# A change to a kernel

A Trainium2 kernel in raw Bass. Each change is traced through the code before it is run; then its result is given, and at the end why.

## The inputs

From the reference program:

~~~python
D_MODEL = 1024
BATCH = 1
SEQ = 128
DEPTH = 2
DEC_BATCH = 1
DEC_SEQ = 256
PAST_LEN = 128
GRID_W = 64
N_HEADS = 8
N_KV_HEADS = 2
HEAD_DIM = 64
GQA_GROUP = N_HEADS // N_KV_HEADS
AXIS_ROPE_DIM = HEAD_DIM // 2
ROPE_THETA = 10000.0
Q_BLOCK = 128
ATT_Q = N_HEADS * HEAD_DIM
ATT_KV = N_KV_HEADS * HEAD_DIM
CONV_CH = 512
CONV_K = 31
FOURIER_GROUPS = 4
FOURIER_GROUP_CH = 128
FOURIER_CH = FOURIER_GROUPS * FOURIER_GROUP_CH
SGU_GROUPS = 4
SGU_GROUP_CH = 128
SGU_CH = SGU_GROUPS * SGU_GROUP_CH
CHUNK = 128
FFN_DIM = 2816
N_SUBLAYERS = 3
N_MOD = 3 * N_SUBLAYERS
EVEN_IN = ATT_Q + 2 * ATT_KV + 2 * CONV_CH
EVEN_OUT = ATT_Q + CONV_CH
ODD_IN = FOURIER_CH + 2 * SGU_CH
ODD_OUT = FOURIER_CH + SGU_CH
N_EVEN = (DEPTH + 1) // 2
N_ODD = DEPTH // 2
RMS_EPS = 1e-6
LN_EPS = 1e-5
kernel_name = 'hybrid_diffusion_prefix_trunk_step'
_drawn_inputs = setup_inputs
def setup_inputs(seed: int = 0) -> dict:
    key = jax.random.key(seed)
    ks = jax.random.split(key, 25)
    def nrm(k, shape, s):
        return jax.random.normal(k, shape, jnp.float32) * s
    return {
        'x_prompt': nrm(ks[0], (BATCH, SEQ, D_MODEL), 1.0),
        'x_sample': nrm(ks[1], (DEC_BATCH, DEC_SEQ, D_MODEL), 1.0),
        'cache_k': nrm(ks[2], (DEC_BATCH, N_EVEN, PAST_LEN, N_KV_HEADS, HEAD_DIM), 1.0),
        'cache_v': nrm(ks[3], (DEC_BATCH, N_EVEN, PAST_LEN, N_KV_HEADS, HEAD_DIM), 1.0),
        'c': nrm(ks[4], (DEC_BATCH, D_MODEL), 1.0),
        'c_ctx': nrm(ks[5], (D_MODEL,), 1.0),
        'w_mod': nrm(ks[6], (DEPTH, D_MODEL, N_MOD * D_MODEL), 0.3 * D_MODEL ** -0.5),
        'b_mod': nrm(ks[7], (DEPTH, N_MOD * D_MODEL), 0.01),
        'norm_g': 1.0 + nrm(ks[8], (DEPTH, N_SUBLAYERS, D_MODEL), 0.05),
        'ffn_w_in': nrm(ks[9], (DEPTH, 2, D_MODEL, 2 * FFN_DIM), D_MODEL ** -0.5),
        'ffn_w_out': nrm(ks[10], (DEPTH, 2, FFN_DIM, D_MODEL), FFN_DIM ** -0.5),
        'ev_w_in': nrm(ks[11], (N_EVEN, D_MODEL, EVEN_IN), D_MODEL ** -0.5),
        'ev_w_out': nrm(ks[12], (N_EVEN, EVEN_OUT, D_MODEL), EVEN_OUT ** -0.5),
        'q_norm_g': 1.0 + nrm(ks[13], (N_EVEN, HEAD_DIM), 0.05),
        'k_norm_g': 1.0 + nrm(ks[14], (N_EVEN, HEAD_DIM), 0.05),
        'conv_w': nrm(ks[15], (N_EVEN, CONV_K, CONV_CH), CONV_K ** -0.5),
        'conv_b': nrm(ks[16], (N_EVEN, CONV_CH), 0.01),
        'conv_norm_g': 1.0 + nrm(ks[17], (N_EVEN, CONV_CH), 0.05),
        'conv_norm_b': nrm(ks[18], (N_EVEN, CONV_CH), 0.01),
        'od_w_in': nrm(ks[19], (N_ODD, D_MODEL, ODD_IN), D_MODEL ** -0.5),
        'od_w_out': nrm(ks[20], (N_ODD, ODD_OUT, D_MODEL), ODD_OUT ** -0.5),
        'sgu_norm_g': 1.0 + nrm(ks[21], (N_ODD, SGU_CH), 0.05),
        'sgu_norm_b': nrm(ks[22], (N_ODD, SGU_CH), 0.01),
        'sgu_w': nrm(ks[23], (N_ODD, SGU_GROUPS, CHUNK, CHUNK), CHUNK ** -0.5),
        'sgu_b': 1.0 + nrm(ks[24], (N_ODD, SGU_GROUPS, CHUNK), 0.01),
    }
def setup_inputs(seed=0):
    import zlib
    import numpy as np
    out = dict(_drawn_inputs(seed))
    spreads = {}
    factors = {'cache_k': 8.0,
     'cache_v': 8.0,
     'b_mod': 3.836,
     'q_norm_g': 8.0,
     'conv_b': 8.0,
     'conv_norm_g': 8.0,
     'conv_norm_b': 8.0,
     'sgu_norm_g': 8.0,
     'sgu_norm_b': 8.0,
     'sgu_b': 8.0}
    for name, (base, spread) in spreads.items():
        noise = np.random.default_rng([zlib.crc32(name.encode()), seed]).standard_normal(out[name].shape)
        drawn = base * np.exp(spread * noise) if base else spread * noise
        out[name] = __import__('jax').numpy.asarray(drawn.astype(out[name].dtype))
    for name, factor in factors.items():
        out[name] = (out[name] * factor).astype(out[name].dtype)
    return out
~~~

## The kernel

This version passes the check below. Parts that the changes do not touch are left out, as marked.

~~~python
from contextlib import ExitStack
import numpy as np
import concourse.bass as bass
import concourse.mybir as mybir
FP32 = mybir.dt.float32
F32R = mybir.dt.float32r
ALU = mybir.AluOpType
ACT = mybir.ActivationFunctionType
AX = mybir.AxisListType
P = 128
D_MODEL, CTX, LAT, PAST = 1024, 128, 256, 128
TOK = CTX + LAT
TT = TOK // P
SEGS = [(0, 0, CTX), (1, CTX, TOK)]
KT = D_MODEL // P
FFN = 2816
FT = FFN // P
HEADS, KV_HEADS, HD = 8, 2, 64
QT = HEADS * HD // P
GRID_W, THETA = 64, 10000.0
CONV_CH, CONV_K = 512, 31
CT = CONV_CH // P
PADW = CONV_K // 2
PAD_AT = [PADW, 2 * PADW + CTX]
PAD_N = 3 * PADW + TOK
CONV_N = PAD_N - (CONV_K - 1)
CONV_AT = [0, CTX + PADW]
N_MOD = 9
N_SUB = 6
MODT = N_MOD * KT
RMS_EPS, LN_EPS = 1e-6, 1e-5
EARLY_TAPS = 3
POOL_TILES, TAP_BUFS = [0, 3], 2
DVE_TILES = [1, 2]
RING = 4
MRING = 3
TRING = 3
STEP_TILES = [1, 2, 1, 2]
UNIT = 2048
HALF = UNIT // 2
FFN_OUT_UNITS = FT // 2
FFN_UNITS = FT + FFN_OUT_UNITS
M0_UNITS, M1_UNITS = 11, 10
_sizes = [FFN_UNITS, M0_UNITS, FFN_UNITS, FFN_UNITS, M1_UNITS, FFN_UNITS]
UNIT0 = [sum(_sizes[:i]) for i in range(6)]
UNITS = sum(_sizes)
PAIR = 2 * P
PAIR_TILES = 2
LOOPS = (FT - 2) // RING
FIRST_TILES = KT * PAIR_TILES
MOD_TILES = 2 * MODT - FIRST_TILES
TILES_BEFORE = {0: TRING, 2: 0, 3: 0, 5: 2}
TILE_LOOPS = {0: LOOPS, 2: LOOPS, 3: LOOPS, 5: 1}
TILES_OUT = {0: [2] * 7 + [1, 0, 0], 2: [1, 1] + [0] * 8, 3: [2] * 5 + [0] * 5, 5: [0] * 10}
TILE0, _t = {}, 0
for _s in (0, 2, 3, 5):
    TILE0[_s] = _t
    _t += TILES_BEFORE[_s] + sum(STEP_TILES) * TILE_LOOPS[_s] + sum(TILES_OUT[_s])
assert _t == MOD_TILES and len(STEP_TILES) == RING and sum(STEP_TILES) % TRING == 0
LAYER_PAIRS = MODT // PAIR_TILES
FFN_OF = {0: (0, 0), 2: (0, 1), 3: (1, 0), 5: (1, 1)}
COND_ROWS = 32
A_BMOD, A_NORM_G, A_ROWS = 0, MODT, MODT + N_SUB * KT
B_BMOD, B_CONV_B = 0, MODT
B_CN_G, B_CN_B, B_SN_G, B_SN_B = (B_CONV_B + CT * i for i in range(1, 5))
B_QG = B_CONV_B + 5 * CT
B_KG, B_ROWS = B_QG + 1, B_QG + 2
R_SWAP, R_COS, R_SIN, R_N = 0, P, P + LAT, P + 2 * LAT
F_CH, F_LAT, F_CTX, F_N = 0, 2 * P, 2 * P + 4 * LAT, 2 * P + 4 * LAT + 2 * P
def shape_constants():
    ident = np.eye(P, dtype=np.float32)
# ... lines 72 to 74 left out
    half = HD // 2
# ... lines 76 to 78 left out
    sin = np.repeat(np.sin(ang), 2, axis=1).T * np.tile([-1.0, 1.0], half)[:, None]
    rope = np.concatenate([swap, np.tile(cos, (2, 1)), np.tile(sin, (2, 1))], axis=1)
    def dft(n):
        a = 2 * np.pi * (np.outer(np.arange(n), np.arange(n)) % n) / n
        return np.cos(a), np.sin(a)
# ... lines 84 to 87 left out
    return (ident, np.ascontiguousarray(rope, dtype=np.float32), np.ascontiguousarray(fourier, dtype=np.float32))
def weight_units(ffn_w_in, ffn_w_out, ev_w_in, ev_w_out, od_w_in, od_w_out):
    units = np.empty((UNITS, P, 2, HALF), np.float32)
    def column_tiles(u, w, tiles):
        for h, t in enumerate(tiles):
            units[u, :, h] = w[:, t * P:(t + 1) * P].reshape(KT, P, P).transpose(1, 0, 2).reshape(P, HALF)
    def out_block(u, w, kt0, d0):
        for h in range(2):
            block = w[(kt0 + 2 * h) * P:(kt0 + 2 * h + 2) * P, d0 * P:(d0 + 4) * P]
            units[u, :, h] = block.reshape(2, P, 4 * P).transpose(1, 0, 2).reshape(P, HALF)
    for s in (0, 2, 3, 5):
        layer, which = FFN_OF[s]
# ... lines 100 to 105 left out
    tiles = [(a0, a0 + CT), (a0 + 1, a0 + CT + 1), (4, 5), (0, 1), (2, 3), (a0 + 2, a0 + CT + 2), (a0 + 3, a0 + CT + 3)]
# ... lines 107 to 115 left out
def modulation_pairs(w_mod):
    w = w_mod[0, :, 0:2 * D_MODEL].reshape(KT, P, 2, KT, P).transpose(3, 1, 0, 2, 4)
    return np.ascontiguousarray(w, dtype=np.float32).reshape(KT, P, UNIT)
def columns(*vectors):
    return np.ascontiguousarray(np.concatenate([np.asarray(v, np.float32).reshape(-1, P) for v in vectors]).T)
def modulation_rows(w_mod):
    w = w_mod.transpose(0, 2, 1).reshape(2 * MODT, P, D_MODEL)[FIRST_TILES:]
    return np.ascontiguousarray(w, dtype=np.float32)
def build(nc, cache_k, cache_v, c, c_ctx, sgu_w, sgu_b, k_ident, k_rope, k_fourier, w_units, w_pairs, w_rows,
          x_cols, cond_cols, cols_a, cols_b, conv_cols, y_cols, new_cache_k, new_cache_v):
    ctx = ExitStack()
    with ctx:
        def sb(name, shape, dt=FP32, stack=ctx):
            return stack.enter_context(nc.sbuf_tensor(name, shape, dt))
        def sem(name):
            return ctx.enter_context(nc.semaphore(name))
# ... lines 132 to 134 left out
        w_lo = sb("w_lo", [P, RING, UNIT], F32R)
        w_hi = sb("w_hi", [P, RING, UNIT], F32R)
        m_raw = sb("m_raw", [P, MRING, UNIT])
        x = sb("x", [P, KT, TOK])
        a_hi = sb("a_hi", [P, KT, TOK], F32R)
        a_lo = sb("a_lo", [P, KT, TOK], F32R)
        ident = sb("ident", [P, P])
        ones = sb("ones", [P, P])
# ... lines 143 to 164 left out
        n_sq = sb("n_sq", [P, KT, TOK], stack=r)
        n_diag = sb("n_diag", [P, TT, P], stack=r)
        n_acc = sb("n_acc", [P, TOK], stack=r)
# ... lines 168 to 207 left out
        ps = ctx.enter_context(nc.psum_tensor("ps", [P, 8, 512], FP32))
        raw_in = [sem(f"raw_in{i}") for i in range(RING)]
        hi_done = sem("hi_done")
        lo_done = sem("lo_done")
        unit_done = sem("unit_done")
        pair_in = [sem(f"pair_in{k}") for k in range(KT)]
        mod_used = sem("mod_used")
        tile_in = [sem(f"tile_in{i}") for i in range(TRING)]
        half_used, tile_used = sem("half_used"), sem("tile_used")
        rows_in, silu_rows = sem("rows_in"), sem("silu_rows")
        part_copied = sem("part_copied")
        cols_done = sem("cols_done")
        first_mods = sem("first_mods")
        const_in, cond_in, x_in = sem("const_in"), sem("cond_in"), sem("x_in")
        vectors_in = sem("vectors_in")
        setup = sem("setup")
        pick_ready = sem("pick_ready")
        cond_ready = sem("cond_ready")
        x_ready = sem("x_ready")
        y_done = sem("y_done")
        sq_done, stat_done, ms_done, root_done, diag_done, bc_done = (
            sem(n) for n in ("sq_done", "stat_done", "ms_done", "root_done", "diag_done", "bc_done"))
        full_done, a_hi_done, a_ready = sem("full_done"), sem("a_hi_done"), sem("a_ready")
# ... lines 231 to 256 left out
        def slot(u):
            return u % RING
        def probs(m):
            return e_sig if m % 2 else prob
        def conv_sum():
            return rot[:].rearrange("p a b -> p (a b)")[:, 0:CONV_N]
        def mod_rows(b):
            return m_raw[:, b // 2, b % 2 * D_MODEL:(b % 2 + 1) * D_MODEL]
        def cond_row(cnd):
            return mod_rows(TRING + cnd)
        def row_products():
            return mod_rows(TRING + 2)
        def first_pair(k):
            return m_raw[:, k, :] if k < MRING else p_raw[:, k - MRING, :]
        @block.sync
        def _(sp):
            def load_unit(u, i=0):
                sp.wait_ge(unit_done, u + 1 + RING * i)
                sp.dma_start(w_raw[:, slot(u), :].unsqueeze(1),
                             w_units[bass.ds(u + i * RING, 1)].rearrange("u p n -> p u n")).then_inc(raw_in[slot(u)], 16)
            def load_pair(k):
                sp.dma_start(first_pair(k), w_pairs[k]).then_inc(pair_in[k], 16)
            def load_tile(n, i=0):
                if n >= TRING:
                    sp.wait_ge(tile_used, n - TRING + 1 + sum(STEP_TILES) * i)
                sp.dma_start(mod_rows(n % TRING).unsqueeze(1),
                             w_rows[bass.ds(n + sum(STEP_TILES) * i, 1)].rearrange("t p n -> p t n")
                             ).then_inc(tile_in[n % TRING], 16)
            def load_ffn(s):
                u0, n = UNIT0[s], TILE0[s]
                if s == 0:
                    load_pair(0)
                    load_unit(u0)
                    load_unit(u0 + 1)
                    for k in range(1, KT):
                        load_pair(k)
                    load_unit(u0 + 2)
                    for dst, src in ((vec_b[:], cols_b), (conv_wt[:], conv_cols)):
                        sp.dma_start(dst, src).then_inc(vectors_in, 16)
                    sp.wait_ge(mod_used, MRING)
                    for cnd, src in enumerate((c_ctx.unsqueeze(0), c)):
                        sp.dma_start(cond_row(cnd), src.to_broadcast([P, D_MODEL])).then_inc(rows_in, 16)
                else:
                    load_unit(u0)
                    load_unit(u0 + 1)
                    load_unit(u0 + 2)
                for _ in range(TILES_BEFORE[s]):
                    load_tile(n)
                    n += 1
                done = 0
                for rounds, with_tiles in ((TILE_LOOPS[s], True), (LOOPS - TILE_LOOPS[s], False)):
                    if rounds:
                        with sp.Fori(0, rounds) as i:
                            for b in range(RING):
                                load_unit(u0 + 3 + RING * done + b, i)
                                if with_tiles:
                                    for t in range(STEP_TILES[b]):
                                        load_tile(n + sum(STEP_TILES[:b]) + t, i)
                        done += rounds
                n += sum(STEP_TILES) * TILE_LOOPS[s]
                for j, tiles in enumerate(TILES_OUT[s]):
                    load_unit(u0 + FT + 1 + j)
                    for _ in range(tiles):
                        load_tile(n)
                        n += 1
            sp.dma_start(cond_raw[:], cond_cols).then_inc(cond_in, 16)
            sp.dma_start(ident[:], k_ident).then_inc(const_in, 16)
            sp.dma_start(vec_a[:], cols_a).then_inc(vectors_in, 16)
            sp.dma_start(x[:], x_cols).then_inc(x_in, 16)
            load_ffn(0)
            u = UNIT0[1]
            for n in range(5):
                load_unit(u + n)
            sp.wait_ge(a_ready, 2 * KT)
            sp.wait_ge(unit_done, RING + UNIT0[1])
            for dst, src in ((rope[:], k_rope), (ck_nat[:], cache_k[0, 0].rearrange("t g d -> t (g d)")),
                             (v_nat[:, TT, :], cache_v[0, 0].rearrange("t g d -> t (g d)"))):
                sp.dma_start(dst, src).then_inc(e_in, 16)
            for n in range(5, M0_UNITS):
                load_unit(u + n)
# ... lines 337 to 339 left out
            for j in range(M1_UNITS):
                load_unit(u + j)
                if j == 3:
                    sp.wait_ge(a_ready, 5 * KT)
                    sp.wait_ge(unit_done, RING + u)
                    for dst, src in ((fourier[:], k_fourier), (ws_nat[:], sgu_w[0].rearrange("g p q -> p g q"))):
                        sp.dma_start(dst, src).then_inc(o_in, 16)
                    for g in range(CT):
                        sp.dma_start(bs[:, g, :], sgu_b[0, g:g + 1, :].to_broadcast([P, P])).then_inc(o_in, 16)
            load_ffn(5)
            for d in range(KT):
                sp.wait_ge(x_ready, KT * N_SUB + d + 1)
                sp.dma_start(y_cols[:, d, :], x[:, d, :]).then_inc(out_done, 16)
            sp.wait_ge(out_done, 16 * KT)
            sp.wait_ge(cache_out, 32)
        @block.gpsimd
        def _(pool):
            nc.gpsimd.memset(cond[:], 0.0).then_inc(setup, 1)
            nc.gpsimd.memset(ones[:], 1.0).then_inc(setup, 1)
            nc.gpsimd.memset(ones_mean[:], 1.0 / CONV_CH).then_inc(setup, 1)
            def add_squares(n):
                for d in range(1, ADDED):
                    pool.wait_ge(sq_done, KT * n + d + 1)
                    if n > 1 or d > 1:
                        pool.wait_ge(acc_done, (ADDED - 1) * (n - 1) + d - 1)
                    first = n_sq[:, 0, :] if d == 1 else n_acc[:]
                    nc.gpsimd.tensor_tensor(n_acc[:], first, n_sq[:, d, :], ALU.add).then_inc(acc_done, 1)
# ... lines 367 to 384 left out
            def add_channel_squares(m, sq):
                for j in range(1, CT):
                    pool.wait_ge(ln_sq, CT * m + j + 1)
                    if m or j > 1:
                        pool.wait_ge(ln_added, (CT - 1) * m + j - 1)
                    nc.gpsimd.tensor_tensor(sq[:, 0, :], sq[:, 0, :], sq[:, j, :], ALU.add).then_inc(ln_added, 1)
# ... lines 391 to 406 left out
        def _(act):
# ... lines 408 to 413 left out
            def split(u, i=0):
                act.wait_ge(raw_in[slot(u)], 16 * (u // RING + 1) + 16 * i)
                act.wait_ge(unit_done, u + 1 + RING * i)
                nc.scalar.activation(w_hi[:, slot(u), :], w_raw[:, slot(u), :], ACT.Copy).then_inc(hi_done, 1)
            def preload(n, func):
                nc.scalar.activation(warm[:, n:n + 1], ones[:, 0:1], func)
            def norm_stats(n):
                preload(n, ACT.Sqrt)
                for d in range(KT):
                    act.wait_ge(x_ready, KT * n + d + 1)
                    nc.scalar.activation(n_sq[:, d, :], x[:, d, :], ACT.Square).then_inc(sq_done, 1)
                act.wait_ge(ms_done, n + 1)
                nc.scalar.activation(stat[:, 4:4 + TT], stat[:, 0:TT], ACT.Sqrt).then_inc(root_done, 1)
            def norm(n, d0=0, d1=KT):
                for d in range(d0, d1):
                    for cnd, lo, hi in SEGS:
                        act.wait_ge(full_done, 2 * (KT * n + d) + cnd + 1)
                        nc.scalar.activation(a_hi[:, d, lo:hi], n_full[:, d, lo:hi], ACT.Identity,
                                             bias=m_shift[:, n, d, cnd:cnd + 1]).then_inc(a_hi_done, 1)
            def ffn(s):
                u0, f = UNIT0[s], FFN_AT[s]
                def step(t, b, i):
                    if u0 + t:
                        split(u0 + t + 2, i)
                    act.wait_ge(unit_done, RING + u0 + t + 1 + RING * i)
                    act.wait_ge(h_ready, FT * f + t + 1 + RING * i)
                    nc.scalar.activation(glu[:, 0, :], ps[:, 2 * b, 0:TOK], ACT.Silu).then_inc(silu_done, 1)
                    act.wait_ge(prod_done, RING + FT * f + t + 1 + RING * i)
                    nc.scalar.activation(h_hi[:, bass.ds(t + RING * i, 1), :], glu[:],
                                         ACT.Copy).then_inc(h_hi_done, 1)
                step(0, 0, 0)
                step(1, 1, 0)
                with act.Fori(0, LOOPS) as i:
                    for b in range(RING):
                        step(2 + b, (2 + b) % RING, i)
                split(u0 + FT + 2)
                ahead = min(FFN_UNITS - FT - 2, UNITS - (u0 + FT + 3))
                with act.Fori(0, ahead // RING) as i:
                    for b in range(RING):
                        split(u0 + FT + 3 + b, i)
                for b in range(ahead // RING * RING, ahead):
                    split(u0 + FT + 3 + b)
                if s < 5:
                    split(u0 + FFN_UNITS + 1)
            norm_stats(0)
            split(0)
            norm(0, 0, 1)
            split(1)
            norm(0, 1, KT)
            split(2)
            act.wait_ge(rows_in, 32)
            for cnd in range(2):
                nc.scalar.activation(cond_row(cnd), cond_row(cnd), ACT.Silu).then_inc(silu_rows, 1)
            ffn(0)
            norm_stats(1)
            norm(1)
            u = UNIT0[1]
            def sigmoid(n, j):
                act.wait_ge(unit_done, RING + u + n + 1)
                if j >= 2:
                    act.wait_ge(glu_done, j - 1)
                nc.scalar.activation(e_sig[:, j % 2, :], ps[:, GLU_BANK[j] + 1, 0:TOK], ACT.Sigmoid).then_inc(sig_done, 1)
# ... lines 476 to 494 left out
            for n in range(2, 5):
                split(u + n + 2)
                tap_products(0, 6 * n - 8, 6 * n - 2)
                act.wait_ge(unit_done, RING + u + n + 1)
                for h in range(2):
                    m = 2 * (n - 2) + h
# ... lines 501 to 527 left out
            def mix_high(j):
                nc.scalar.activation(a_hi[:, j, :], ps[:, j % 2, 0:TOK], ACT.Copy).then_inc(mix_hi, 1)
# ... lines 530 to 563 left out
            def layer_norm_root(m, src):
                for j in range(CT):
                    act.wait_ge(ln_xc, CT * m + j + 1)
                    nc.scalar.activation(qk_sq[:, j, :] if m == 0 else o_sq[:, j, :], src[:, j, :],
                                         ACT.Square).then_inc(ln_sq, 1)
                act.wait_ge(ln_ms, m + 1)
                nc.scalar.activation(stat_row[:, 0:TT], stat[:, 0:TT], ACT.Sqrt).then_inc(ln_root, 1)
# ... lines 571 to 624 left out
            for g in range(CT):
                act.wait_ge(o_bias, g + 1)
                nc.scalar.activation(a_hi[:, CT + g, :], o_sq[:, g, :], ACT.Copy).then_inc(mix_hi, 1)
            split(u + 9)
            split(u + 10)
# ... lines 630 to 634 left out
        def _(dve):
            self_n = [0]
            def mark(ins):
                ins.then_inc(dve_self, 1)
                self_n[0] += 1
                return self_n[0]
            def split(u, i=0):
                dve.wait_ge(hi_done, u + 1 + RING * i)
                nc.vector.tensor_tensor(w_lo[:, slot(u), :], w_raw[:, slot(u), :], w_hi[:, slot(u), :].bitcast(FP32),
                                        ALU.subtract).then_inc(lo_done, 1)
            def part_copy(k):
                dve.wait_ge(mod_used, k + 1)
                if k >= 2:
                    dve.wait_ge(cols_done, k - 1)
                nc.vector.tensor_copy(mod_part[:, k % 2, :], ps[:, SUM_BANK[k % 2], 0:PAIR]).then_inc(part_copied, 1)
            def first_modulation(k):
                dve.wait_ge(cols_done, k + 1)
                nc.vector.tensor_scalar(m_shift[:, 0, k, :], ps[:, 7, 0:2], vec_a[:, A_BMOD + k:A_BMOD + k + 1], None, ALU.add)
                nc.vector.tensor_scalar(m_scale[:, 0, k, :], ps[:, 7, 2:4], scale_bias[:, k:k + 1],
                                        vec_a[:, A_NORM_G + k:A_NORM_G + k + 1], ALU.add, ALU.mult).then_inc(first_mods, 1)
            def mod_tile(n, i=0):
                step = sum(STEP_TILES)
                dve.wait_ge(tile_in[n % TRING], 16 * (n // TRING + 1) + 16 * (step // TRING) * i)
                if n:
                    dve.wait_ge(half_used, n + step * i)
                for cnd, out, done in ((0, row_products(), half_used), (1, mod_rows(n % TRING), tile_used)):
                    nc.vector.scalar_tensor_tensor(
                        out, mod_rows(n % TRING), 1.0, cond_row(cnd), ALU.mult, ALU.mult,
                        accum_out=mod_cols[:, bass.ds(FIRST_TILES + n + step * i, 1), cnd]).then_inc(done, 1)
            def mod_ready(tiles):
                dve.wait_ge(tile_used, tiles - FIRST_TILES)
            def bias(s, which):
                layer, m = s // 3, 3 * (s % 3) + which
                v, base = (vec_a, A_BMOD) if layer == 0 else (vec_b, B_BMOD)
                return v[:, base + m * KT:base + (m + 1) * KT].unsqueeze(2).to_broadcast([P, KT, 2])
            def raw_mod(s, which):
                t = (s // 3) * MODT + (3 * (s % 3) + which) * KT
                return mod_cols[:, t:t + KT, :]
            def modulation_in(s):
                mod_ready((3 * s + 2) * KT)
                mark(nc.vector.tensor_tensor(m_shift[:, s], raw_mod(s, 0), bias(s, 0), ALU.add))
                dve.wait_ge(dve_self, mark(nc.vector.tensor_tensor(m_scale[:, s], raw_mod(s, 1), bias(s, 1), ALU.add)))
                g = vec_a[:, A_NORM_G + s * KT:A_NORM_G + (s + 1) * KT].unsqueeze(2).to_broadcast([P, KT, 2])
                dve.wait_ge(dve_self, mark(nc.vector.scalar_tensor_tensor(
                    m_scale[:, s], m_scale[:, s], 1.0, g, ALU.add, ALU.mult)))
            def modulation_gate(s):
                mod_ready(3 * (s + 1) * KT)
                n = mark(nc.vector.tensor_tensor(m_gate[:, s], raw_mod(s, 2), bias(s, 2), ALU.add))
                dve.wait_ge(dve_self, n)
                if s % 3 != 1:
                    dve.wait_ge(dve_self, mark(nc.vector.tensor_scalar(m_gate[:, s], m_gate[:, s], 0.5, None, ALU.mult)))
            def residual(s, d):
                for cnd, lo, hi in SEGS:
                    ins = nc.vector.scalar_tensor_tensor(x[:, d, lo:hi], ps[:, d, lo:hi], m_gate[:, s, d, cnd:cnd + 1],
                                                         x[:, d, lo:hi], ALU.mult, ALU.add)
                ins.then_inc(x_ready, 1)
            def norm_stats(n):
                dve.wait_ge(stat_done, n + 1)
                nc.vector.tensor_scalar(stat[:, 0:TT], ps[:, 0, 0:TT], 1.0 / D_MODEL, RMS_EPS,
                                        ALU.mult, ALU.add).then_inc(ms_done, 1)
                dve.wait_ge(root_done, n + 1)
                dve.wait_ge(dve_self, mark(nc.vector.reciprocal(stat[:, 8:8 + TT], stat[:, 4:4 + TT])))
                nc.vector.tensor_tensor(n_diag[:], ident[:].unsqueeze(1).to_broadcast([P, TT, P]),
                                        stat[:, 8:8 + TT].unsqueeze(2).to_broadcast([P, TT, P]), ALU.mult).then_inc(diag_done, 1)
            def scaled(n, d):
                for cnd, lo, hi in SEGS:
                    nc.vector.scalar_tensor_tensor(n_full[:, d, lo:hi], ps[:, BC_BANK[n], lo:hi],
                                                   m_scale[:, n, d, cnd:cnd + 1], x[:, d, lo:hi],
                                                   ALU.mult, ALU.mult).then_inc(full_done, 1)
            def low(n, d):
                for cnd, lo, hi in SEGS:
                    dve.wait_ge(a_hi_done, 2 * (KT * n + d) + cnd + 1)
                    ins = nc.vector.scalar_tensor_tensor(a_lo[:, d, lo:hi], n_full[:, d, lo:hi],
                                                         m_shift[:, n, d, cnd:cnd + 1],
                                                         a_hi[:, d, lo:hi].bitcast(FP32), ALU.add, ALU.subtract)
                ins.then_inc(a_ready, 1)
            def norm(n):
                dve.wait_ge(bc_done, n + 1)
                for d in range(KT + 1):
                    if d < KT:
                        scaled(n, d)
                    if d >= 1:
                        low(n, d - 1)
            def ffn(s):
                u0, f, n = UNIT0[s], FFN_AT[s], TILE0[s]
                def step(t, b, i, tiles):
                    if u0 + t:
                        split(u0 + t + 2, i)
                    dve.wait_ge(silu_done, FT * f + t + 1 + RING * i)
                    nc.vector.tensor_tensor(glu[:, 0, :], glu[:, 0, :], ps[:, 2 * b + 1, 0:TOK],
                                            ALU.mult).then_inc(prod_done, 1)
                    dve.wait_ge(h_hi_done, FT * f + t + 1 + RING * i)
                    nc.vector.tensor_tensor(h_lo[:, bass.ds(t + RING * i, 1), :], glu[:],
                                            h_hi[:, bass.ds(t + RING * i, 1), :].bitcast(FP32),
                                            ALU.subtract).then_inc(h_ready, 1)
                    for tile in tiles:
                        mod_tile(tile, i)
                step(0, 0, 0, [])
                if s == 0:
                    dve.wait_ge(silu_rows, 2)
                step(1, 1, 0, range(n, n + TILES_BEFORE[s]))
                n += TILES_BEFORE[s]
                done = 0
                for rounds, with_tiles in ((TILE_LOOPS[s], True), (LOOPS - TILE_LOOPS[s], False)):
                    if rounds:
                        with dve.Fori(0, rounds) as i:
                            for b in range(RING):
                                at = n + sum(STEP_TILES[:b])
                                step(2 + RING * done + b, (2 + b) % RING, i, range(at, at + STEP_TILES[b] * with_tiles))
                        done += rounds
                n += sum(STEP_TILES) * TILE_LOOPS[s]
                for j, tiles in enumerate(TILES_OUT[s]):
                    if u0 + FT + 2 + j < UNITS:
                        split(u0 + FT + 2 + j)
                    for _ in range(tiles):
                        mod_tile(n)
                        n += 1
                if s < 5:
                    split(u0 + FFN_UNITS + 1)
                modulation_gate(s)
                if s < 5:
                    modulation_in(s + 1)
                for d in range(KT):
                    if d < KT - 1:
                        dve.wait_ge(y_done, (KT - 1) * f + M_Y[s] + d + 1)
                    else:
                        dve.wait_ge(unit_done, RING + u0 + FFN_UNITS)
                    residual(s, d)
            dve.sem_inc(lo_done, RING)
            dve.sem_inc(prod_done, RING)
            dve.sem_inc(h_ready, 1)
            dve.wait_ge(const_in, 16)
            nc.vector.tensor_reduce(mod_pick[:], ident[:].rearrange("p (a b) -> p b a", a=4)[:, 0:2, :], axis=AX.X,
                                    op=ALU.add).then_inc(pick_ready, 1)
            dve.wait_ge(x_in, 16)
            dve.sem_inc(x_ready, KT)
            dve.wait_ge(vectors_in, 16)
            dve.wait_ge(dve_self, mark(nc.vector.tensor_scalar(
                scale_bias[:], vec_a[:, A_BMOD + KT:A_BMOD + 2 * KT], 1.0, None, ALU.add)))
            part_copy(0)
            first_modulation(0)
            norm_stats(0)
            split(0)
            dve.wait_ge(bc_done, 1)
            dve.wait_ge(first_mods, 1)
            scaled(0, 0)
            low(0, 0)
            part_copy(1)
            first_modulation(1)
            split(1)
            for k in range(1, KT):
                dve.wait_ge(first_mods, k + 1)
                scaled(0, k)
                if k + 1 < KT:
                    part_copy(k + 1)
                low(0, k)
                if k + 1 < KT:
                    first_modulation(k + 1)
            split(2)
            dve.wait_ge(vectors_in, 48)
# ... lines 795 to 812 left out
            def glu_mul(j):
                dve.wait_ge(sig_done, j + 1)
                dve.wait_ge(e_zero, 1)
                for sgm, lo, hi in SEGS:
                    ins = nc.vector.tensor_tensor(padded[:, j, PAD_AT[sgm]:PAD_AT[sgm] + hi - lo],
                                                  e_sig[:, j % 2, lo:hi], ps[:, GLU_BANK[j], lo:hi], ALU.mult)
                ins.then_inc(glu_done, 1)
# ... lines 820 to 831 left out
            NS = 2 * TT * (QT + 1)
# ... lines 833 to 861 left out
            def attention(m):
                width = CTX if m % TT == 0 else LAT + PAST
                at = slice(2 * m, 2 * m + 2)
                bank = SCORE_BANK[m % 2]
                dve.wait_ge(score_done, m + 1)
                a = mark(nc.vector.tensor_reduce(smax[:, at], ps[:, bank:bank + 2, 0:width], axis=AX.X, op=ALU.max))
                dve.wait_ge(dve_self, a)
                nc.vector.tensor_scalar(smaxn[:, at], smax[:, at], -(HD ** -0.5), None, ALU.mult).then_inc(max_done, 1)
            def normalize(m):
                width = CTX if m % TT == 0 else LAT + PAST
                dve.wait_ge(exp_done, m + 1)
                dve.wait_ge(dve_self, mark(nc.vector.reciprocal(srec[:, 2 * m:2 * m + 2], ssum[:, 2 * m:2 * m + 2])))
                for h in range(2):
                    buf = probs(m)[:, h, 0:width]
                    ins = nc.vector.tensor_scalar(buf, buf, srec[:, 2 * m + h:2 * m + h + 1], None, ALU.mult)
                ins.then_inc(prob_done, 1)
            def mix_low(j, src):
                dve.wait_ge(mix_hi, j + 1)
                nc.vector.tensor_tensor(a_lo[:, j, :], src, a_hi[:, j, :].bitcast(FP32), ALU.subtract).then_inc(mix_ready, 1)
# ... lines 881 to 902 left out
            def layer_norm(m, src, dst, sq, at):
                dve.wait_ge(ln_mean_done, m + 1)
                for j in range(CT):
                    for sgm, lo, hi in SEGS:
                        ins = nc.vector.tensor_tensor(dst[:, j, lo:hi], src[:, j, at[sgm]:at[sgm] + hi - lo],
                                                      ps[:, 4, lo:hi], ALU.subtract)
                    ins.then_inc(ln_xc, 1)
            def layer_norm_scale(m, bank, diag):
                dve.wait_ge(ln_stat, m + 1)
                nc.vector.tensor_scalar(stat[:, 0:TT], ps[:, bank, 0:TT], 1.0 / CONV_CH, LN_EPS, ALU.mult, ALU.add).then_inc(ln_ms, 1)
                dve.wait_ge(ln_root, m + 1)
                dve.wait_ge(dve_self, mark(nc.vector.reciprocal(stat[:, 8:8 + TT], stat_row[:, 0:TT])))
                for tt in range(TT):
                    ins = nc.vector.tensor_scalar(diag[:, tt, :], ident[:], stat[:, 8 + tt:9 + tt], None, ALU.mult)
                ins.then_inc(ln_diag, 1)
# ... lines 918 to 995 left out
        def _(pe):
            mm = nc.tensor.matmul
            def three(out, whi, wlo, mhi, mlo, start, stop):
                mm(out, whi, mhi, start=start, stop=False)
                mm(out, whi, mlo, start=False, stop=False)
                return mm(out, wlo, mhi, start=False, stop=stop)
            def tile_of(w, u, n):
                return w[:, slot(u), n * P:(n + 1) * P]
            def in_unit(u, banks, i=0):
                pe.wait_ge(lo_done, RING + u + 1 + RING * i)
                for k in range(KT):
                    for h in range(2):
                        ins = three(ps[:, banks + h, 0:TOK], tile_of(w_hi, u, h * KT + k), tile_of(w_lo, u, h * KT + k),
                                    a_hi[:, k, :], a_lo[:, k, :], k == 0, k == KT - 1)
                ins.then_inc(unit_done, 1)
            def first_units(u, banks, n, together=True):
# ... lines 1012 to 1024 left out
                for k in range(KT):
                    pe.wait_ge(a_ready, KT * n + k + 1)
                    for m in range(2):
# ... lines 1028 to 1030 left out
                        if k == KT - 1:
                            ins.then_inc(unit_done, 1)
            def mod_sums(k):
                pe.wait_ge(pair_in[k], 16)
                if k >= 2:
                    pe.wait_ge(part_copied, k - 1)
                for t in range(KT):
                    j = t % 4
                    ins = mm(ps[32 * j:32 * j + 32, SUM_BANK[k % 2], 0:PAIR], cond[:, t, :],
                             first_pair(k)[:, t * PAIR:(t + 1) * PAIR], start=t < 4, stop=t >= 4)
                ins.then_inc(mod_used, 1)
            def mod_columns(k):
                pe.wait_ge(part_copied, k + 1)
                if k:
                    pe.wait_ge(first_mods, k)
                for q in range(PAIR_TILES):
                    ins = mm(ps[:, 7, 2 * q:2 * q + 2], mod_part[:, k % 2, q * P:(q + 1) * P], mod_pick[:], start=True, stop=True)
                ins.then_inc(cols_done, 1)
            def token_sums(out, src, k, last):
                for tt in range(TT):
                    ins = mm(out[:, tt:tt + 1], src[:, tt * P:(tt + 1) * P], ones[:, 0:1], start=(k == 0 and tt == 0),
                             stop=last, skip_group_check=True)
                return ins
            def spread(bank, diag):
                for tt in range(TT):
                    ins = mm(ps[:, bank, tt * P:(tt + 1) * P], ones[:], diag[:, tt, :], start=True, stop=True)
                return ins
            def norm_sums(n):
                for d in range(ADDED, KT):
                    pe.wait_ge(sq_done, KT * n + d + 1)
                    token_sums(ps[:, 0, :], n_sq[:, d, :], d - ADDED, False)
                pe.wait_ge(acc_done, (ADDED - 1) * n)
                token_sums(ps[:, 0, :], n_acc[:], 1, True).then_inc(stat_done, 1)
            def norm_spread(n):
                pe.wait_ge(diag_done, n + 1)
                spread(BC_BANK[n], n_diag).then_inc(bc_done, 1)
            def norm(n):
                norm_sums(n)
                norm_spread(n)
            def ffn(s):
                u0, f = UNIT0[s], FFN_AT[s]
                def step(t, i):
                    pe.wait_ge(prod_done, FT * f + t + 1 + RING * i)
                    in_unit(u0 + t, 2 * (t % RING), i)
                if s:
                    first_units(u0, (0, 2), s)
                with pe.Fori(0, LOOPS) as i:
                    for b in range(RING):
                        step(2 + b, i)
                def out_unit(u, t, i, first=False):
                    pe.wait_ge(lo_done, RING + u + 1 + RING * i)
                    for h in range(2):
                        fm = bass.ds(2 * t + h + 2 * RING * i, 1)
                        mhi, mlo = h_hi[:, fm, :], h_lo[:, fm, :]
                        for d in (4, 5, 6, 7, 0, 1, 2, 3) if first else range(KT):
                            if first and h == 0 and d % 2 == 0:
                                pe.wait_ge(prod_done, RING + FT * f + FT - {4: 3, 6: 2, 0: 1, 2: 0}[d])
                            ins = three(ps[:, d:d + 1, 0:TOK], tile_of(w_hi, u, h * KT + d), tile_of(w_lo, u, h * KT + d),
                                        mhi, mlo, first and h == 0, False)
                    ins.then_inc(unit_done, 1)
                pe.wait_ge(h_ready, 1 + FT * f + 2)
                out_unit(u0 + FT, 0, 0, True)
                pe.wait_ge(h_ready, 1 + FT * (f + 1))
                rounds = (FFN_OUT_UNITS - 2) // RING
                with pe.Fori(0, rounds) as i:
                    for b in range(RING):
                        out_unit(u0 + FT + 1 + b, 1 + b, i)
                for t in range(1 + RING * rounds, FFN_OUT_UNITS - 1):
                    out_unit(u0 + FT + t, t, 0)
                u = u0 + FFN_UNITS - 1
                pe.wait_ge(lo_done, RING + u + 1)
                for d in range(KT):
                    for h in range(2):
                        ft = FT - 2 + h
                        ins = three(ps[:, d, 0:TOK], tile_of(w_hi, u, h * KT + d), tile_of(w_lo, u, h * KT + d),
                                    h_hi[:, ft, :], h_lo[:, ft, :], False, h == 1)
                    ins.then_inc(y_done if d < KT - 1 else unit_done, 1)
            def proj_out(u, kt0, d0, last, ready, beside=None):
                pe.wait_ge(lo_done, RING + u + 1)
                for d in range(4):
                    for k in range(4):
# ... lines 1112 to 1114 left out
                        ins = three(ps[:, d0 + d, 0:TOK], tile_of(w_hi, u, at), tile_of(w_lo, u, at),
                                    a_hi[:, kt0 + k, :], a_lo[:, kt0 + k, :], not last and k == 0, last and k == 3)
                    if last:
                        ins.then_inc(y_done if d < 3 else unit_done, 1)
                    if d == 2 and beside is not None:
                        beside()
                if not last:
                    ins.then_inc(unit_done, 1)
            pe.sem_inc(unit_done, RING)
            pe.wait_ge(cond_ready, 2)
            mod_sums(0)
            pe.wait_ge(pick_ready, 1)
            mod_columns(0)
            for d in range(KT):
                pe.wait_ge(sq_done, d + 1)
                ins = token_sums(ps[:, 0, :], n_sq[:, d, :], d, d == KT - 1)
            ins.then_inc(stat_done, 1)
            norm_spread(0)
            mod_sums(1)
            mod_columns(1)
            for k in range(KT):
                if k + 2 < KT:
                    mod_sums(k + 2)
                pe.wait_ge(a_ready, k + 1)
                for m in range(2):
                    if k == 0:
                        pe.wait_ge(lo_done, RING + m + 1)
                    for h in range(2):
                        ins = three(ps[:, 2 * m + h, 0:TOK], tile_of(w_hi, m, h * KT + k), tile_of(w_lo, m, h * KT + k),
                                    a_hi[:, k, :], a_lo[:, k, :], k == 0, k == KT - 1)
                    if k == KT - 1:
                        ins.then_inc(unit_done, 1)
                if k + 2 < KT:
                    mod_columns(k + 2)
            ffn(0)
            norm(1)
            u = UNIT0[1]
            first_units(u, GLU_BANK, 1, False)
            in_unit(u + 2, QKV_BANK[2])
            in_unit(u + 3, QKV_BANK[3])
            def qk_sums(j):
                pe.wait_ge(qk_sq_done, (j + 1) % (QT + 1) + 1)
                for tt in range(TT):
                    n = 2 * (TT * j + tt)
                    ins = mm(ps[:, 6, n:n + 2], qk_sq[:, j, tt * P:(tt + 1) * P], pick_half[:], start=True, stop=True)
                return ins
# ... lines 1161 to 1197 left out
            def scores(m):
                j, tt = m // TT, m % TT
                keys = slice(0, CTX) if tt == 0 else slice(CTX, TOK + PAST)
                if m >= 2:
                    pe.wait_ge(exp_done, m - 1)
                for h in range(2):
                    o = h * HD
                    ins = mm(ps[:, SCORE_BANK[m % 2] + h, 0:keys.stop - keys.start], qk[o:o + HD, j, tt * P:(tt + 1) * P],
                             kdup[o:o + HD, j // 2, keys], start=True, stop=True)
                ins.then_inc(score_done, 1)
            def flip(m):
                pe.wait_ge(prob_done, m + 1)
                if m == 0:
                    pe.wait_ge(glu_done, CT)
                for h in range(2):
                    if m:
                        pe.wait_ge(pt_copied, 2 * m + h - 1)
                    for k in range(1 if m % TT == 0 else 3):
                        ins = nc.tensor.transpose(ps[:, 6 + h, k * P:(k + 1) * P], probs(m)[:, h, k * P:(k + 1) * P], ident[:])
                    ins.then_inc(pt_done, 1)
# ... lines 1218 to 1238 left out
            def means(src, at):
                for sgm, lo, hi in SEGS:
                    ins = mm(ps[:, 4, lo:hi], ones_mean[:], src[:, at[sgm]:at[sgm] + hi - lo], start=True, stop=True)
                ins.then_inc(ln_mean_done, 1)
            def variances(m, sq, bank):
                pe.wait_ge(ln_added, (CT - 1) * (m + 1))
                token_sums(ps[:, bank, :], sq[:, 0, :], 0, True).then_inc(ln_stat, 1)
# ... lines 1246 to 1250 left out
            def spread_beside():
                pe.wait_ge(ln_diag, 1)
                for tt in range(TT):
                    ins = mm(ps[:, 4 + tt, TOK:], ones[:], e_diag[:, tt, :], start=False, stop=False, skip_group_check=True)
                ins.then_inc(ln_bc, 1)
# ... lines 1256 to 1323 left out
FFN_AT = {0: 0, 2: 1, 3: 2, 5: 3}
M_Y = {0: 0, 2: 6, 3: 6, 5: 12}
O_BANK = [0, 2, 6, 0, 2, 6]
O_ZBANK = [0, 1, 2, 3, 5, 0]
O_VBANK = [7, 1, 2]
GLU_BANK = [0, 6, 4, 6]
QKV_BANK = {2: 2, 3: 4, 4: 0}
BC_BANKS = [0, 1, 2, 3, 7]
SWAP_BANKS = [(0, 2, 2), (2, 4, 0), (4, 5, 1)]
ADDED = KT - 2
SCORE_BANK = [4, 2]
PAIR_STEPS = QT * TT
SUM_BANK = [6, 4]
BC_BANK = [5, 5, 7, 7, 7, 7]
_INS = ["cache_k", "cache_v", "c", "c_ctx", "sgu_w", "sgu_b"]
_VECTORS = ["b_mod", "norm_g", "conv_b", "conv_norm_g", "conv_norm_b", "sgu_norm_g", "sgu_norm_b", "q_norm_g", "k_norm_g"]
_PROJECTIONS = ["ffn_w_in", "ffn_w_out", "ev_w_in", "ev_w_out", "od_w_in", "od_w_out"]
_OUTS = [(P, KT, TOK), (1, 1, CTX, KV_HEADS, HD), (1, 1, CTX, KV_HEADS, HD)]
def kernel(**inputs):
    import concourse.bacc as bacc
# ... lines 1344 to 1355 left out
    named["cols_b"] = columns(vectors["b_mod"][1], *(vectors[n] for n in _VECTORS[2:7]),
                              *(np.tile(vectors[n], 2) for n in _VECTORS[7:]))
    named["conv_cols"] = np.ascontiguousarray(np.asarray(inputs["conv_w"])[0].reshape(CONV_K, CT, P).transpose(2, 1, 0))
    arrays, args = {}, []
    for name, a in named.items():
        arrays[f"in_{name}"] = a
        args.append(nc.dram_tensor(f"in_{name}", a.shape, mybir.dt.from_np(a.dtype), kind="ExternalInput").ap())
    for i, shape in enumerate(_OUTS):
        args.append(nc.dram_tensor(f"out_{i}", shape, FP32, kind="ExternalOutput").ap())
# ... lines 1365 to 1370 left out
~~~

## The check

Each version is built for the chip and then run in the instruction-level simulator with its race detector on. The run must end, and the outputs must be finite and agree with the reference within bounds. A version can fail by a data race, a semaphore race, a deadlock, NaN or inf, wrong values, a read of memory that it has not written, or a refusal by the build. The simulator fills memory that was never written with NaN and refuses most reads of bytes that still belong to an earlier tile.

## Change 1, to the kernel above

~~~diff
--- before.py
+++ after.py
@@ -33,8 +33,8 @@
 POOL_TILES, TAP_BUFS = [0, 3], 2
 DVE_TILES = [1, 2]
 RING = 4
-MRING = 3
-TRING = 3
+MRING = 5
+TRING = 6
 STEP_TILES = [1, 2, 1, 2]
 UNIT = 2048
 HALF = UNIT // 2
@@ -49,7 +49,7 @@
 LOOPS = (FT - 2) // RING
 FIRST_TILES = KT * PAIR_TILES
 MOD_TILES = 2 * MODT - FIRST_TILES
-TILES_BEFORE = {0: TRING, 2: 0, 3: 0, 5: 2}
+TILES_BEFORE = {0: 3, 2: 0, 3: 0, 5: 2}
 TILE_LOOPS = {0: LOOPS, 2: LOOPS, 3: LOOPS, 5: 1}
 TILES_OUT = {0: [2] * 7 + [1, 0, 0], 2: [1, 1] + [0] * 8, 3: [2] * 5 + [0] * 5, 5: [0] * 10}
 TILE0, _t = {}, 0
@@ -218,6 +218,7 @@
         part_copied = sem("part_copied")
         cols_done = sem("cols_done")
         first_mods = sem("first_mods")
+        first_sums = sem("first_sums")
         const_in, cond_in, x_in = sem("const_in"), sem("cond_in"), sem("x_in")
         vectors_in = sem("vectors_in")
         setup = sem("setup")
@@ -285,10 +286,11 @@
             def load_ffn(s):
                 u0, n = UNIT0[s], TILE0[s]
                 if s == 0:
+                    load_unit(u0)
                     load_pair(0)
-                    load_unit(u0)
+                    load_pair(1)
                     load_unit(u0 + 1)
-                    for k in range(1, KT):
+                    for k in range(2, KT):
                         load_pair(k)
                     load_unit(u0 + 2)
                     for dst, src in ((vec_b[:], cols_b), (conv_wt[:], conv_cols)):
@@ -322,7 +324,9 @@
             sp.dma_start(cond_raw[:], cond_cols).then_inc(cond_in, 16)
             sp.dma_start(ident[:], k_ident).then_inc(const_in, 16)
             sp.dma_start(vec_a[:], cols_a).then_inc(vectors_in, 16)
-            sp.dma_start(x[:], x_cols).then_inc(x_in, 16)
+            for h in range(2):
+                half = slice(h * KT // 2, (h + 1) * KT // 2)
+                sp.dma_start(x[:, half, :], x_cols[:, half, :]).then_inc(x_in, 16)
             load_ffn(0)
             u = UNIT0[1]
             for n in range(5):
@@ -457,9 +461,9 @@
                     split(u0 + FFN_UNITS + 1)
             norm_stats(0)
             split(0)
-            norm(0, 0, 1)
+            norm(0, 0, 2)
             split(1)
-            norm(0, 1, KT)
+            norm(0, 2, KT)
             split(2)
             act.wait_ge(rows_in, 32)
             for cnd in range(2):
@@ -767,22 +771,35 @@
             nc.vector.tensor_reduce(mod_pick[:], ident[:].rearrange("p (a b) -> p b a", a=4)[:, 0:2, :], axis=AX.X,
                                     op=ALU.add).then_inc(pick_ready, 1)
             dve.wait_ge(x_in, 16)
-            dve.sem_inc(x_ready, KT)
+            dve.sem_inc(x_ready, KT // 2)
+            dve.wait_ge(x_in, 32)
+            dve.sem_inc(x_ready, KT // 2)
             dve.wait_ge(vectors_in, 16)
             dve.wait_ge(dve_self, mark(nc.vector.tensor_scalar(
                 scale_bias[:], vec_a[:, A_BMOD + KT:A_BMOD + 2 * KT], 1.0, None, ALU.add)))
+            for d in range(1, KT):
+                dve.wait_ge(sq_done, d + 1)
+                if d > 1:
+                    dve.wait_ge(first_sums, d - 1)
+                nc.vector.tensor_tensor(n_acc[:], n_sq[:, 0, :] if d == 1 else n_acc[:], n_sq[:, d, :],
+                                        ALU.add).then_inc(first_sums, 1)
+            norm_stats(0)
             part_copy(0)
+            split(0)
             first_modulation(0)
-            norm_stats(0)
-            split(0)
+            part_copy(1)
             dve.wait_ge(bc_done, 1)
             dve.wait_ge(first_mods, 1)
             scaled(0, 0)
             low(0, 0)
-            part_copy(1)
             first_modulation(1)
+            dve.wait_ge(first_mods, 2)
+            scaled(0, 1)
+            low(0, 1)
+            part_copy(2)
             split(1)
-            for k in range(1, KT):
+            first_modulation(2)
+            for k in range(2, KT):
                 dve.wait_ge(first_mods, k + 1)
                 scaled(0, k)
                 if k + 1 < KT:
@@ -1059,14 +1076,20 @@
                 for d in range(ADDED, KT):
                     pe.wait_ge(sq_done, KT * n + d + 1)
                     token_sums(ps[:, 0, :], n_sq[:, d, :], d - ADDED, False)
+                keep_busy(2)
                 pe.wait_ge(acc_done, (ADDED - 1) * n)
                 token_sums(ps[:, 0, :], n_acc[:], 1, True).then_inc(stat_done, 1)
             def norm_spread(n):
                 pe.wait_ge(diag_done, n + 1)
                 spread(BC_BANK[n], n_diag).then_inc(bc_done, 1)
+            def keep_busy(n):
+                for _ in range(n):
+                    mm(ps[:, IDLE_BANK, 0:P], ones[:], ident[:], start=True, stop=True)
             def norm(n):
                 norm_sums(n)
+                keep_busy(BUSY_SUMS)
                 norm_spread(n)
+                keep_busy(BUSY_SPREAD)
             def ffn(s):
                 u0, f = UNIT0[s], FFN_AT[s]
                 def step(t, i):
@@ -1121,31 +1144,37 @@
                 if not last:
                     ins.then_inc(unit_done, 1)
             pe.sem_inc(unit_done, RING)
+            pe.wait_ge(setup, 3)
+            pe.wait_ge(const_in, 16)
+            keep_busy(BUSY_OPENING)
+            pe.wait_ge(first_sums, KT - 1)
+            token_sums(ps[:, 0, :], n_acc[:], 0, True).then_inc(stat_done, 1)
+            keep_busy(BUSY_SUMS)
+            norm_spread(0)
             pe.wait_ge(cond_ready, 2)
             mod_sums(0)
             pe.wait_ge(pick_ready, 1)
             mod_columns(0)
-            for d in range(KT):
-                pe.wait_ge(sq_done, d + 1)
-                ins = token_sums(ps[:, 0, :], n_sq[:, d, :], d, d == KT - 1)
-            ins.then_inc(stat_done, 1)
-            norm_spread(0)
             mod_sums(1)
             mod_columns(1)
+            def first_tile(m, k):
+                if k == 0:
+                    pe.wait_ge(lo_done, RING + m + 1)
+                for h in range(2):
+                    ins = three(ps[:, 2 * m + h, 0:TOK], tile_of(w_hi, m, h * KT + k), tile_of(w_lo, m, h * KT + k),
+                                a_hi[:, k, :], a_lo[:, k, :], k == 0, k == KT - 1)
+                if k == KT - 1:
+                    ins.then_inc(unit_done, 1)
             for k in range(KT):
                 if k + 2 < KT:
                     mod_sums(k + 2)
                 pe.wait_ge(a_ready, k + 1)
-                for m in range(2):
-                    if k == 0:
-                        pe.wait_ge(lo_done, RING + m + 1)
-                    for h in range(2):
-                        ins = three(ps[:, 2 * m + h, 0:TOK], tile_of(w_hi, m, h * KT + k), tile_of(w_lo, m, h * KT + k),
-                                    a_hi[:, k, :], a_lo[:, k, :], k == 0, k == KT - 1)
-                    if k == KT - 1:
-                        ins.then_inc(unit_done, 1)
+                first_tile(0, k)
+                if k:
+                    first_tile(1, k - 1)
                 if k + 2 < KT:
                     mod_columns(k + 2)
+            first_tile(1, KT - 1)
             ffn(0)
             norm(1)
             u = UNIT0[1]
@@ -1331,6 +1360,8 @@
 BC_BANKS = [0, 1, 2, 3, 7]
 SWAP_BANKS = [(0, 2, 2), (2, 4, 0), (4, 5, 1)]
 ADDED = KT - 2
+BUSY_OPENING = 22
+IDLE_BANK, BUSY_SUMS, BUSY_SPREAD = 1, 5, 8
 SCORE_BANK = [4, 2]
 PAIR_STEPS = QT * TT
 SUM_BANK = [6, 4]
~~~

### Trace

1. The diff, hunk by hunk.
- Constants: `MRING` 3→5 and `TRING` 3→6 move `m_raw`, `p_raw`, `tile_in`, `cond_row` and `row_products`. `TILES_BEFORE[0]` stays 3, now as a literal.
- New semaphore `first_sums`.
- SP: unit 0 comes before pair 0 and pair 1 before unit 1. `x` is loaded in two halves on `x_in`.
- ACT: `norm(0, 0, 2)`, then split(1), then the rest.
- DVE: `x_ready` is raised in two halves. DVE sums squares into `n_acc`, and the opening is reordered.
- PE: `keep_busy` writes bank 1. The opening sums use `n_acc`, and the first units are skewed through `first_tile`.
- Constants `BUSY_*` and `IDLE_BANK = 1`.

2. Shapes in `m_raw`. `mod_rows(b)` takes row b // 2. Tiles use slots 0..5 (rows 0..2), `cond_row` uses 6 and 7 (row 3), and `row_products` uses 8 (row 4, first half). Row 4 exists with `MRING` 5. The assertion `sum(STEP_TILES) % TRING == 0` gives 6 % 6 = 0. The tile total keeps its value because `TILES_BEFORE[0]` is still 3. `m_raw` grows by 16 KiB per partition; the allocation of `p_raw` is left out, so the space total cannot be formed.

3. Do the row loads overwrite pairs still in use? SP waits `mod_used` ≥ `MRING` = 5 before the condition rows and tiles. Pairs 0..4 are then consumed, and they fill all of `m_raw`. PE reaches `mod_sums(4)` without needing those rows. This place is ordered.

4. The opening sums. DVE waits `sq_done` ≥ d + 1 for d = 1..7, and `first_sums` ≥ d - 1 from d = 2 on, so each add waits for the previous one (d = 2 needs 1, d = 7 needs 6). PE waits `first_sums` ≥ 7, which is the number of increments. The operands `n_acc` and `n_sq` are SBUF, legal for DVE. `token_sums(..., 0, True)` starts bank 0 once, at tt = 0, and writes distinct columns. `norm_stats(0)` reads after `stat_done` ≥ 1.

5. Could the new opening block in a circle? DVE: `norm_stats(0)` needs `stat_done`, which PE gives before `cond_ready`. `part_copy(0)` needs `mod_sums(0)`, after the spread; the spread needs `diag_done`, which DVE gives first. `first_modulation(0)` needs `mod_columns(0)`, after part 0. `part_copy(1)` needs `mod_sums(1)` and `cols_done` ≥ 0. `part_copy(2)` needs `mod_sums(2)`, which PE issues at k = 0 before waiting `a_ready`. `split(1)` needs ACT's `split(1)`, after `a_hi` 0 and 1, which need only `scaled(0, 1)`. `first_modulation(2)` needs `mod_columns(2)`: PE issues it after `first_tile(0, 0)`, needing `lo_done` ≥ 5 and `a_ready` ≥ 1, both given earlier. At k = 1, `first_tile(1, 0)` needs `lo_done` ≥ 6, given by `split(1)`. At k = 7 unit 0 finishes, and the trailing call finishes unit 1. No cycle appears.

6. Bank 1 in `keep_busy`. In the opening it precedes `first_tile(0, 0)`, which starts bank 1 afresh on the same engine, and matmuls complete in program order. In a later norm, `keep_busy(2)` follows `sq_done` ≥ KT * n + 8, hence `x_ready` for all d, so the DVE residual read of bank 1 is complete. `BC_BANK` is 5 or 7, so the DVE reads of the spread do not meet bank 1. The opening waits `setup` ≥ 3 and `const_in` ≥ 16, so `ones` and `ident` are written.

7. `x_in` now counts two DMAs, and `dve.wait_ge(x_in, 16)` intends only the first half. The Trainium skill's DMA page warns that two DMAs in flight on one semaphore can fill the count from either. Nothing makes SP wait between the halves, so this is a possible semaphore fault on the chip. The printed kernel that passes also waits `vectors_in` ≥ 16 with later loads on that semaphore and no completion wait between them. That suggests the checker may not report this form, though it does not make the form sound.

8. The tile ring: is each reuse of a slot guarded? `load_tile` has `if n >= TRING:` around `sp.wait_ge(tile_used, ...)`. The test uses the Python base n, while the loaded tile is `n + 6 * i`. For s = 0, three tiles come before the loop, so the loop bases are 3..8. Under the old `TRING` of 3 every base passed the test. Now bases 3, 4 and 5 fail it, so their loads have no `tile_used` wait on any trip.

9. Trip i = 0: tiles 3, 4, 5 go into fresh slots 3, 4, 5, which is harmless. Tiles 6, 7, 8 wait `tile_used` ≥ 1, 2, 3. Trip i = 1, b = 0: tile 9 goes to slot 3, which holds tile 3. The required fact is `tile_used` ≥ 4, but SP has last seen 3. Middle trip i = 2: tile 15 goes over tile 9, needing 10, with 9 last seen. Last trip i = 4: tile 27 goes over tile 21, needing 22, with 21 last seen. Tiles 4 and 5, at b = 1, are unguarded likewise.

10. Does the unit wait close it? Before tile 9, SP runs `load_unit(3, 1)`, waiting `unit_done` ≥ 8, that is units 0..3 done. PE's unit 3 waits `prod_done` ≥ 4, which `dve.sem_inc(prod_done, RING)` meets at the start, and `lo_done` ≥ 8, meaning split(3). DVE issues split(3) at the head of step 1. Its order after that is tiles 0..2, then step 2 with split(4) and the product, and only then `mod_tile(3)`. Unit 3 can therefore finish while tile 3 is unread.

11. Consequence. The tile 9 DMA writes slot 3 while `scalar_tensor_tensor` for tile 3 reads it twice and, for cnd = 1, writes products back into `mod_rows(3)`. DVE's `tile_in[3]` ≥ 16 orders only tile 3's arrival. Roughly, unit 3 has 48 matmuls of 384 columns, comparable to DVE's three tiles plus split(4), so the overlap is also near in time. The later `tile_in[3]` ≥ 32 wait orders nothing here.

12. Other places. For s = 2, 3, 5 the bases are at least 48, so the guard stands. In `mod_tile` the factor `step // TRING` is 1, giving 16 * (n // 6 + 1) + 16 * i: base 3 at i = 1 waits 32, consistent with two loads into slot 3.

13. Weighing. The missing `tile_used` wait is an absent order on every schedule, from tile 9 on. The shared `x_in` count comes earlier but is only a possible report, as is a mixed count on `tile_in[3]`. The forecast is a data race between the SP tile load and the DVE tile read in `m_raw`.

Verdict before the run: it fails with a data race (chance of passing: 4 in 100).

### Result

The version failed with a semaphore race.

~~~text
SemaphoreRace: DVE (I-2386) waits for semaphore $132 x_in >= 16, which can be met by SP (I-55) (incremented it to 16) and also by SP (I-56) (incremented it to 32): on hardware the wait may pass after either.
~~~

## Trying a fix

Step 7 found it: DVE's `x_in` >= 16 intends I-55, the first half, but I-56 shares the semaphore. The second half needs its own. Steps 8 to 11's missing `tile_used` guard is mended too: six tiles before the loop make every loop base at least `TRING`.

~~~diff
--- before.py
+++ after.py
@@ -50,7 +50,7 @@
 FIRST_TILES = KT * PAIR_TILES
 MOD_TILES = 2 * MODT - FIRST_TILES
-TILES_BEFORE = {0: 3, 2: 0, 3: 0, 5: 2}
+TILES_BEFORE = {0: TRING, 2: 0, 3: 0, 5: 2}
 TILE_LOOPS = {0: LOOPS, 2: LOOPS, 3: LOOPS, 5: 1}
-TILES_OUT = {0: [2] * 7 + [1, 0, 0], 2: [1, 1] + [0] * 8, 3: [2] * 5 + [0] * 5, 5: [0] * 10}
+TILES_OUT = {0: [2] * 6 + [0] * 4, 2: [1, 1] + [0] * 8, 3: [2] * 5 + [0] * 5, 5: [0] * 10}
 TILE0, _t = {}, 0
 for _s in (0, 2, 3, 5):
@@ -220,4 +220,5 @@
         first_mods = sem("first_mods")
         first_sums = sem("first_sums")
+        x_rest_in = sem("x_rest_in")
         const_in, cond_in, x_in = sem("const_in"), sem("cond_in"), sem("x_in")
         vectors_in = sem("vectors_in")
@@ -327,5 +328,5 @@
             for h in range(2):
                 half = slice(h * KT // 2, (h + 1) * KT // 2)
-                sp.dma_start(x[:, half, :], x_cols[:, half, :]).then_inc(x_in, 16)
+                sp.dma_start(x[:, half, :], x_cols[:, half, :]).then_inc(x_rest_in if h else x_in, 16)
             load_ffn(0)
             u = UNIT0[1]
@@ -773,5 +774,5 @@
             dve.wait_ge(x_in, 16)
             dve.sem_inc(x_ready, KT // 2)
-            dve.wait_ge(x_in, 32)
+            dve.wait_ge(x_rest_in, 16)
             dve.sem_inc(x_ready, KT // 2)
             dve.wait_ge(vectors_in, 16)
~~~

Each half of `x` now has a semaphore with one increment, so neither wait can be met by the other load. Loop bases become 6 to 11, so all pass `n >= TRING`; tile 9 waits `tile_used` >= 4. Block 0 still has 6 + 30 + 12 = 48 tiles. The new risks are a left-out wait on `x_in` and one more semaphore. The early wait on `vectors_in` stays as in the passing kernel, and another hidden fault remains possible. Chance of passing: 80 in 100.

The patched version passed the check.

The pass shows the split semaphores and new tile schedule clear every check; it was not run on a chip. The patch cures the `x_in` fault and keeps both halves. The tile hunks, untested alone, guard the reuse but give up the change's literal `TILES_BEFORE` of 3: DVE takes six tiles in step 1 and three fewer beside the output units.

## Why change 1 failed

The rule that decides the case: an increment that a wait did not count, and that could meet the wait in place of one that it counted, is safe only when it is ordered after the wait, or after the increments that the wait counted. The second half-load is ordered after neither. Before the change one load of `x` was the only printed increment of `x_in`, so 16 meant all of it. The Trainium skill's page "DMA: Bandwidth & Descriptors" says that up to 16 engines post their own increments, so on a chip 16 may mix both halves, and ACT could square tiles of `x` before their bytes arrive.

The trace in hindsight. Step 7 found the fault and cited the right warning. It then discounted it because the passing kernel waits `vectors_in` ≥ 16 with later loads on that semaphore. One unreported instance does not show that adjacent loads go unreported. Why `vectors_in` was not reported is not settled by the printed text; the patched version leaves it unchanged.

Step 13 called the shared `x_in` count "only a possible report" and forecast the data race instead, so it named the wrong failure. The `x_in` ambiguity needs no particular schedule: two unordered increments could meet one wait.

Steps 8 to 11 hold on recount, but no run reached a report of that race. The patched version does not have it: with six tiles before the loop, tile 9 has base 9 on trip 0, and the wait is for 9 - 6 + 1 = 4, the use of tile 3.

To carry over. When one DMA is split into several so that consumers can start early, check each intermediate wait: if a later piece's increment of the same semaphore is ordered neither after the wait nor after the increments that the wait counts, the count does not say which piece landed. Where that increment could meet the wait in place of one that it counts, treat that as a fault at the first such wait, whatever a similar unreported wait elsewhere suggests.
